# A change to a kernel

A Trainium2 kernel in raw Bass. Each change is traced through the code before it is run; then its result is given, and at the end why.

## The inputs

From the reference program:

~~~python
D_MODEL = 1024
BATCH = 1
SEQ = 256
DEPTH = 2
ATT_HEADS = 8
ATT_HEAD_DIM = 64
ATT_WIDTH = ATT_HEADS * ATT_HEAD_DIM
DILATED_PATTERNS = ((128, 1), (512, 4), (2048, 16))
ATT_BLOCK = 128
ROPE_THETA = 500000.0
ROPE_DIM = ATT_HEAD_DIM // 4
MLSTM_HEADS = 4
MLSTM_HEAD_DIM = 128
MLSTM_WIDTH = MLSTM_HEADS * MLSTM_HEAD_DIM
MLSTM_CHUNK = 64
CONV_WIDTH = 4
FORGET_BIAS = 3.0
D_FF = 4 * D_MODEL
NORM_EPS = 1e-6
COL_AQ = 0
COL_AK = COL_AQ + ATT_WIDTH
COL_AV = COL_AK + ATT_WIDTH
COL_MQ = COL_AV + ATT_WIDTH
COL_MK = COL_MQ + MLSTM_WIDTH
COL_MV = COL_MK + MLSTM_WIDTH
COL_MO = COL_MV + MLSTM_WIDTH
COL_MI = COL_MO + MLSTM_WIDTH
COL_MF = COL_MI + MLSTM_HEADS
COL_GA = COL_MF + MLSTM_HEADS
COL_GB = COL_GA + D_MODEL
D_IN = COL_GB + D_MODEL
N_BRANCH = 4
BRANCH_W = 256
GM_GROUPS = 4
GM_CHUNK = 128
GM_GD = BRANCH_W // GM_GROUPS
POOL_WINDOWS = (2, 4, 8, 16)
POOL_GD = BRANCH_W // len(POOL_WINDOWS)
ATT_HEADS_2 = 4
ATT_HD = BRANCH_W // ATT_HEADS_2
IDX_HD = 32
def setup_inputs(seed=0):
    out = dict(first_inputs(seed))
    for name, value in second_inputs(seed + 1).items():
        if name != "x":
            out[name + "_2"] = value
    return out
def setup_inputs(seed=0):
    import zlib
    import numpy as np
    out = dict(_drawn_inputs(seed))
    spreads = {}
    factors = {'gm_v_g_2': 3.214, 'conv_ln_b_2': 4.981, 'conv_b_2': 3.331, 'conv_ln_g_2': 2.841}
    for name, (base, spread) in spreads.items():
        noise = np.random.default_rng([zlib.crc32(name.encode()), seed]).standard_normal(out[name].shape)
        drawn = base * np.exp(spread * noise) if base else spread * noise
        out[name] = __import__('jax').numpy.asarray(drawn.astype(out[name].dtype))
    for name, factor in factors.items():
        out[name] = (out[name] * factor).astype(out[name].dtype)
    return out
~~~

## The kernel

This version passes the check below. Parts that the changes do not touch are left out, as marked.

~~~python
import math
from contextlib import ExitStack
import numpy as np
import concourse.bass as bass
from concourse import mybir
from concourse.alu_op_type import AluOpType as ALU
F32, F32R, I32 = mybir.dt.float32, mybir.dt.float32r, mybir.dt.int32
ACT = mybir.ActivationFunctionType
AX = mybir.AxisListType
P = 128
SEQ, DM, DEPTH = 256, 1024, 2
TT = SEQ // P
KT = DM // P
CH = 2048
# ... lines 15 to 17 left out
AH, AD = 8, 64
MH, MD = 4, 128
RH = 8
CONV = 4
CA = 63
FF_A = 16
BW, BH, BD = 256, 4, 64
IH, ID = 4, 32
TOPK = 64
TAPS = 31
CB = 99
FF_B = 11
NBR = 4
PA_NORM, PA_MLP, PA_BQK, PA_CW, PA_CB, PA_MN, PA_MG, PA_END = np.cumsum([0, 8, 8, 8, 32, 8, 4, 1])
ROWS_A = 4 * 512 + 8
GATE_COLS = (0, 1024, 512, 1536)
# ... lines 34 to 40 stand in the diff
                          "rstd_ready")}
CARRIED.update(xT_done="qkT_done", uv_done="yaT_done", hT_done="hnT_done", rbc_done="nm_done", up0_done="s_done",
               xH_ready="qkF_ready", x_ready="ya_split", nH_ready="yaH_ready", n_ready="yb_split")
CARRIED.update(s_evicted="t_evicted", s_scaled="conv_ready", glu_ready="convt_ready")
CARRIED.update(gate_evicted="gate_evicted", branch_ready="branch_ready", mixT_done="mixT_done", branch_tile="gates_ready",
               gm_done="den_copied", cdiag_ready="tap_ready", hc_ready="mo_ready", r_stored="r_stored", r_spread="r_spread", y0_ready="qk_summed")
class Signal:
    def __init__(self, sem, per, start=0):
        self.sem, self.per, self.start = sem, per, start
    def at(self, layer, n):
        return layer * self.per + (self.start + n)
# ... lines 52 to 55 left out
        self.sem, self.per, self.n = sem, per, 0
# ... lines 57 to 59 left out
    def at(self, layer, later=0):
        return layer * self.per + (self.n - later)
# ... lines 62 to 79 left out
def rsqrt(dve, ch, layer, y, v, t, done=None):
# ... lines 81 to 95 left out
        ins = dve.scalar_tensor_tensor(y, t, -1.5, y, ALU.add, ALU.mult)
# ... lines 97 to 117 left out
    def upto(self, c):
        while self.next <= c:
            self.split(*self.args, self.next)
            self.next += 1
# ... lines 122 to 131 left out
    for bank, kts in zip(banks, rows):
# ... lines 133 to 139 left out
    for bank, kts in zip(banks, rows):
# ... lines 141 to 145 left out
def f_pair(k, pe, c, bank, count):
# ... lines 147 to 151 left out
        both = k.ps[:, bank + n, :].rearrange("p (s n t) -> p s n t", s=2, t=TT)
# ... lines 153 to 156 left out
    for n in range(2):
        high = in_pairs(k.ps[:, bank + n, 0:SEQ])
        for kt in range(KT):
            end = pe.matmul(high, lo[:, kt, n * P:(n + 1) * P], halves_in_turn(k.aH[:, kt, :]), start=False, stop=kt == KT - 1)
# ... lines 161 to 164 left out
def t_last(k, pe, chunks, out, part_done=None):
    for tt in range(TT):
        for n, (c, act) in enumerate(chunks):
# ... lines 168 to 181 left out
def t_chunk(k, pe, c, kts, cols, act, out, first, end, tile_done=None, between=None, part_done=None, enter=None):
# ... lines 183 to 187 left out
    for tt in range(TT):
        for h in range(max(1, cols // 512)):
            for i, kt in enumerate(kts):
# ... lines 191 to 199 left out
        if tt == 0 and between is not None:
            between()
    ins.then_inc(k.chunk_done, 1)
def t_late(k, pe, c, count, kts, cols, act, out, first, end, between=None, enter=None):
# ... lines 204 to 208 left out
    for tt in range(TT):
        for h in range(max(1, cols // 512)):
            for i, kt in enumerate(kts):
# ... lines 212 to 217 left out
        if tt == 0 and between is not None:
            between()
    pe.wait_ge(k.lo_ready, count)
    for tt in range(TT):
        for h in range(max(1, cols // 512)):
            for i, kt in enumerate(kts):
# ... lines 224 to 226 left out
def last_pair(k, pe, c0, c1, act0, act1, out, part_done, wait1, between):
# ... lines 228 to 244 left out
    if between is not None:
        between()
# ... lines 247 to 253 left out
    ins = act.activation(k.w_hi[s][:, cols], k.raw[:, s, cols], ACT.Copy)
# ... lines 255 to 265 left out
    ins = dve.tensor_tensor(k.w_lo[s][:, cols], k.raw[:, s, cols], k.w_hi[s][:, cols].bitcast(F32), ALU.subtract)
    if h == 1:
        ins.then_inc(k.lo_ready, 1)
def residual(k, dve, st, layer, c, n, scale, parts=((0, 0), (0, 1), (1, 0), (1, 1))):
    for tt, h in parts:
# ... lines 271 to 275 left out
        if scale is None:
            ins = dve.tensor_tensor(x, x, y, ALU.add)
        else:
            ins = dve.scalar_tensor_tensor(x, y, scale[:, tt:tt + 1], x, ALU.mult, ALU.add)
# ... lines 280 to 289 left out
def raw_transpose(k, pe, layer, n, stage):
    for b in range(4):
        if b % 2 == 0:
            pe.wait_ge(k.x_new.sem, k.x_new.at(layer, 4 * n + 3 + b // 2))
        for kk in range(2):
            for tt in range(TT):
                kt = 2 * b + kk
                ins = pe.transpose(k.ps[:, 4 + b, kk * SEQ + tt * P:kk * SEQ + (tt + 1) * P],
                                   k.x[:, tt, kt * P:(kt + 1) * P], k.ident)
        ins.then_inc(k.nT_done.sem, 1)
def high_of(k, act, layer, stage, gain, dst, blocks=range(4)):
    for b in blocks:
        act.wait_ge(k.nT_done.sem, k.nT_done.at(layer, 4 * stage + b + 1))
        for kk in range(2):
            kt = 2 * b + kk
            ins = act.activation(dst[:, kt, :], k.ps[:, 4 + b, kk * SEQ:(kk + 1) * SEQ], ACT.Copy,
                                 scale=gain[:, kt:kt + 1])
        ins.then_inc(k.aH_ready.sem, 1)
def low_of(k, dve, layer, stage, gain, high, dst, blocks=range(4)):
    for b in blocks:
        dve.wait_ge(k.aH_ready.sem, k.aH_ready.at(layer, 4 * stage + b + 1))
        for kk in range(2):
            kt = 2 * b + kk
            ins = dve.scalar_tensor_tensor(dst[:, kt, :], k.ps[:, 4 + b, kk * SEQ:(kk + 1) * SEQ],
                                           gain[:, kt:kt + 1], high[:, kt, :].bitcast(F32),
# ... lines 315 to 318 left out
def first_block(nc, k, d, sems, block):
    with ExitStack() as ctx:
        def sb(name, shape, dt=F32):
            return ctx.enter_context(nc.sbuf_tensor(name, shape, dt))
        def sig(name, per, start=0):
            k.signals[name] = Signal(sems.enter_context(nc.semaphore("a_" + name)), per, start)
            return k.signals[name]
        st = Stream(0, CA)
        consts = k.consts
        k.ident = consts[:, KA_ID:KA_FREQ]
# ... lines 329 to 331 left out
        par = sb("a_par", [P, int(PA_END)])
# ... lines 333 to 339 left out
        R3 = sb("R3", [P, 8 * (SEQ + CONV - 1)])
# ... lines 341 to 345 left out
        z_pad = R3[:, :].rearrange("p (f n) -> p f n", f=8)
        ml_w = [R3[:, 0:MH * SEQ].rearrange("p (h n) -> p h n", h=MH),
                R3[:, MH * SEQ:MH * (SEQ + P)].rearrange("p (h n) -> p h n", h=MH)]
        v_tok = sb("v_tok", [P, TT, AH, AD + 1])
        mv_tok = sb("mv_tok", [P, TT, MH, MD + 1])
        mqk = sb("mqk", [P, 8, SEQ])
        gates = sb("a_gates", [P, 16, SEQ])
        mo = sb("mo", [P, MH, SEQ])
        hn = sb("hn", [P, TT * MH * MD])
        ya = sb("ya", [P, TT * AH * AD])
        hn_v = hn[:, :].rearrange("p (t h d) -> p (t h) d", t=TT, h=MH)
        hn_t = hn[:, :].rearrange("p (t h d) -> p t h d", t=TT, h=MH)
# ... lines 358 to 360 left out
        g_rows = hn[0:MH, :].rearrange("p (a n) -> p a n", a=4)
        forget, fall = hn[32:32 + MH, 0:SEQ], hn[32:32 + MH, SEQ:2 * SEQ]
        ones = sb("ones", [P, SEQ])
        first_use = sb("first_use", [P, 1])
        ml_cols = sb("ml_cols", [P, 2, TT, MH])
        exp_m = sb("exp_m", [P, TT, MH])
        small = sb("small", [P, 6, TT * MH])
# ... lines 368 to 370 left out
        gate_banks, proj_banks, mixed_banks = ((4, 5), (0, 1), (0, 1), (6, 7)), ((2, 3), (0, 1)), ((6, 7), (0, 1))
# ... lines 372 to 402 left out
        half_ready = sig("half_ready", 1)
        x0_loaded, x1_loaded, half0_loaded, half1_loaded = (
            sig("x0_loaded", 0), sig("x1_loaded", 0), sig("half0_loaded", 0), sig("half1_loaded", 0))
        part_high, part_low = sig("part_high", 0), sig("part_low", 0)
        X_PARTS = tuple((tt, b) for tt in range(TT) for b in range(4))
        x_tile = lambda tt, kt: k.ps[:, ((4, 5, 6, 7), (2, 3, 4, 5))[tt][kt // 2], (kt % 2) * P:(kt % 2 + 1) * P]
# ... lines 409 to 415 stand in the diff
        logit_ready = sig("logit_ready", 2)
        sc_done, max_ready, exp_ready = sig("sc_done", 2), sig("max_ready", 2), sig("exp_ready", 2)
        rows_ready, nm_done, epre_ready, et_ready = (
            sig("rows_ready", 1), sig("nm_done", 1), sig("epre_ready", 1), sig("et_ready", 1))
        max_stored, max_spread = sig("max_stored", 16), sig("max_spread", 16)
        s_done, wt_ready, num_done, num_copied = sig("s_done", 1), sig("wt_ready", 1), sig("num_done", 1), sig("num_copied", 1)
# ... lines 422 to 428 left out
        dve_chain = sig("dve_chain", DVE_A)
# ... lines 430 to 454 left out
        def _(pool):
# ... lines 456 to 459 left out
            def spread_max(l):
                pool.wait_ge(rows_ready.sem, rows_ready.at(l, 1))
                pool.dma_start(max_line, hn[0:MH, 2 * SEQ:3 * SEQ]).then_inc(max_stored.sem, 16)
# ... lines 463 to 477 left out
            for l in range(1, DEPTH):
# ... lines 479 to 487 left out
                pool.dma_start(par[:, :], d.par_a[l * P:(l + 1) * P, :]).then_inc(par_loaded.sem, 16)
# ... lines 489 to 522 left out
        def _(act):
            act.dma_start(par[:, :], d.par_a[0:P, :]).then_inc(par0_loaded.sem, 16)
# ... lines 525 to 527 left out
            def x_part_high(tt, b):
                act.wait_ge(k.nT_done.sem, 4 * tt + b + 1)
                for kt in (2 * b, 2 * b + 1):
                    ins = act.activation(k.aH[:, kt, tt * P:(tt + 1) * P], x_tile(tt, kt), ACT.Copy,
                                         scale=par[:, PA_NORM + kt:PA_NORM + kt + 1])
# ... lines 533 to 550 left out
            for l in range(DEPTH):
                high = Splitter(first_high_split, k, act, st, l, 2)
                if l == 0:
                    first_high()
                else:
                    square_sum(k, act, l, 0, 0, junk)
                    act.wait_ge(par_loaded.sem, par_loaded.at(l, 16))
                    high_of(k, act, l, 0, par[:, PA_NORM:PA_MLP], k.aH)
                high.upto(2)
# ... lines 560 to 568 left out
                high.upto(6)
# ... lines 570 to 574 left out
                high.upto(9)
                act.wait_ge(gate_ready.sem, gate_ready.at(l, 1))
                act.activation(fall, fall, ACT.Exp, scale=-1.0).then_inc(gexp_ready.sem, 1)
                act.wait_ge(gexp_ready.sem, gexp_ready.at(l, 1))
                act.activation(fall, fall, ACT.Ln, bias=1.0).then_inc(gexp_ready.sem, 1)
                high.upto(11)
                for b in range(4):
                    act.wait_ge(qkT_done.sem, qkT_done.at(l, b + 1))
                    act.activation(qkF[:, 2 * b:2 * b + 2, :].rearrange("p f n -> p (f n)"), k.ps[:, 4 + b, :],
                                   ACT.Copy).then_inc(qkF_ready.sem, 1)
                def conv_tanh(j):
# ... lines 586 to 598 stand in the diff
                        ins = act.activation(logit[qt][:, h, :], logit[qt][:, h, :], ACT.Exp,
                                             bias=rmax[:, qt, h:h + 1], scale=AD ** -0.5,
                                             accum_out=rsum[:, qt, h:h + 1])
                    ins.then_inc(exp_ready.sem, 1)
                def gate_tanh(g):
                    act.wait_ge(gate_evicted.sem, gate_evicted.at(l, 2 * g + 2))
                    v = gates[:, 4 * g:4 * g + 4, :].rearrange("p f n -> p (f n)")
                    act.activation(v, v, ACT.Tanh, scale=0.5).then_inc(gates_ready.sem, 1)
                high.upto(16)
                conv_tanh(1)
                high.upto(17)
                act.wait_ge(epre_ready.sem, epre_ready.at(l, 1))
                for s in range(TT):
                    for h in range(MH):
                        act.activation(ml_w[s][:, h, :], ml_w[s][:, h, :], ACT.Exp, bias=ml_cols[:, 0, s, h:h + 1])
                act.activation(exp_m[:, :, :], ml_cols[:, 1], ACT.Exp, scale=-1.0).then_inc(et_ready.sem, 1)
                high.upto(18)
                act.wait_ge(mo_evicted.sem, mo_evicted.at(l, 2))
                act.activation(mo[:, :, :].rearrange("p f n -> p (f n)"), mo[:, :, :].rearrange("p f n -> p (f n)"), ACT.Tanh,
                               scale=0.5).then_inc(mo_ready.sem, 1)
# ... lines 619 to 623 left out
                high.upto(19)
                soft(0)
                high.upto(20)
                def weights_T(i):
                    act.wait_ge(pT_done.sem, pT_done.at(l, i + 1))
                    for n, b in enumerate(((4, 5), (6, 7), (2, 3))[i]):
# ... lines 630 to 639 left out
                high.upto(21)
# ... lines 641 to 644 left out
                high.upto(22)
                act.wait_ge(hnT_done.sem, hnT_done.at(l, 1))
                for h in range(MH):
                    ins = act.activation(yH[:, 4 + h, :], k.ps[:, 2 + h // 2, (h % 2) * SEQ:(h % 2 + 1) * SEQ], ACT.Copy,
                                         scale=par[:, PA_MN + h:PA_MN + h + 1])
                ins.then_inc(ybH_ready.sem, 1)
                high.upto(23)
# ... lines 652 to 656 left out
                high.upto(25)
                gate_tanh(3)
                for h in range(2):
                    high.upto((27, 30)[h])
                    for b in range(2):
                        i = 2 * h + b
                        act.wait_ge(mixT_done.sem, mixT_done.at(l, i + 1))
                        act.activation(nH[:, 2 * i:2 * i + 2, :].rearrange("p f n -> p (f n)"), k.ps[:, mixed_banks[h][b], :],
                                       ACT.Copy, scale=0.5).then_inc(mixH_ready.sem, 1)
                high.upto(FFC)
                square_sum(k, act, l, 1, 0, junk)
                high.upto(FFC + 1)
                high_of(k, act, l, 1, par[:, PA_MLP:PA_BQK], k.aH, range(2))
                square_sum(k, act, l, 1, 1, junk)
                high.upto(FFC + 2)
# ... lines 672 to 692 left out
        def _(dve):
# ... lines 694 to 725 left out
            def x_part_low(tt, b):
                dve.wait_ge(k.aH_ready.sem, X_PARTS.index((tt, b)) + 1)
                for kt in (2 * b, 2 * b + 1):
                    cols = slice(tt * P, (tt + 1) * P)
                    ins = dve.scalar_tensor_tensor(k.aL[:, kt, cols], x_tile(tt, kt), par[:, PA_NORM + kt:PA_NORM + kt + 1],
# ... lines 731 to 757 left out
            for l in range(DEPTH):
                low = Splitter(first_low_split, k, dve, st, l, 2 if l == 0 else 1)
                before, ch = ch, Chain(dve_chain.sem, DVE_A)
# ... lines 761 to 764 left out
                else:
                    dve.wait_ge(par_loaded.sem, par_loaded.at(l, 16))
                    low_of(k, dve, l, 0, par[:, PA_NORM:PA_MLP], k.aH, k.aL)
# ... lines 768 to 770 left out
                taps, qk_bias = par[:, PA_CW:PA_CB].rearrange("p (t f) -> p f t", t=CONV), par[:, PA_BQK:PA_CW]
                dve.tensor_scalar(z_pad[:, :, 0:CONV - 1], last(qk_bias, CONV - 1), -1.0, None, ALU.mult).then_inc(ch.sem, ch.one())
                dve.tensor_reduce(small[:, 0, :], taps, AX.X, ALU.add).then_inc(ch.sem, ch.one())
# ... lines 774 to 776 left out
                dve.tensor_tensor(par[:, PA_CB:PA_MN], par[:, PA_CB:PA_MN], small[:, 0, :], ALU.add).then_inc(ch.sem, ch.one())
                dve.tensor_scalar(par[:, PA_MN:PA_MG], par[:, PA_MN:PA_MG], 0.5, None, ALU.mult).then_inc(half_ready.sem, 1)
                dve.wait_ge(row_loaded.sem, row_loaded.at(l, 16))
                b_row, a_row, negM, m_row = (g_rows[:, i, :] for i in range(4))
                for n in range(4):
# ... lines 782 to 792 left out
                    if n == 1:
# ... lines 794 to 797 left out
                        for tt in range(TT):
                            q1, q2 = qk_tok[:, tt, :, 0:RH], qk_tok[:, tt, :, RH:2 * RH]
                            cs, sn = mid(cos[:, tt, :], 2 * AH), mid(sin[:, tt, :], 2 * AH)
                            for i, (a, b) in enumerate(((q1, cs), (q2, sn), (q2, cs), (q1, sn))):
# ... lines 802 to 809 left out
                    if n == 2:
# ... lines 811 to 813 left out
                        by_high, by_low = (hn[0:32 + MH, i * SEQ:(i + 1) * SEQ] for i in (2, 3))
                        dve.tensor_reduce(by_high, k.ps[0:32 + MH, GATE_BANK, :].rearrange("p (a n) -> p n a", a=2), AX.X, ALU.add)\
                           .then_inc(ch.sem, ch.one())
                        dve.tensor_tensor(by_low.rearrange("p (t n) -> p t n", t=TT), k.ps[64:96 + MH, GATE_BANK, 0:SEQ].rearrange("p (t n) -> p t n", t=TT),
                                          r_tokens[64:96 + MH], ALU.mult).then_inc(ch.sem, ch.one())
                        dve.wait_ge(ch.sem, ch.at(l, 1))
                        high_tokens = by_high.rearrange("p (t n) -> p t n", t=TT)
                        dve.tensor_tensor(high_tokens, high_tokens, r_tokens[0:32 + MH], ALU.mult).then_inc(ch.sem, ch.one())
                        dve.wait_ge(ch.sem, ch.at(l))
                        gate_bias = par[:, PA_MG:PA_END]
                        dve.scalar_tensor_tensor(forget, by_high[32:32 + MH], gate_bias[32:32 + MH], by_low[32:32 + MH], ALU.add, ALU.add)\
                           .then_inc(ch.sem, ch.one())
                        dve.scalar_tensor_tensor(a_row, by_high[0:MH], gate_bias[0:MH], by_low[0:MH], ALU.add, ALU.add)\
# ... lines 827 to 830 left out
                        one4 = ones[0:MH, :]
# ... lines 832 to 842 left out
                        dve.tensor_tensor(m_row, m_row, b_row, ALU.add).then_inc(rows_ready.sem, 1)
                def conv_out(i):
                    dve.wait_ge(k.chunk_done, st.results(l, 9 + i))
                    z = z_pad[:, 2 * i:2 * i + 2, CONV - 1:].rearrange("p f (t n) -> p f t n", t=TT)
                    r_both = r_tokens.unsqueeze(1).broadcast_to([P, 2, TT, P])
                    sum_halves(dve, z_pad[:, 2 * i:2 * i + 2, CONV - 1:], k, qk_banks[i])\
# ... lines 849 to 873 stand in the diff
                    dve.scalar_tensor_tensor(v, ya[:, :], 1.0, v, ALU.add, ALU.mult).then_inc(mqk_ready.sem, 1)
# ... lines 875 to 882 stand in the diff
                low.upto(14)
                def masked(qt):
                    dve.wait_ge(sc_done.sem, sc_done.at(l, 2 - qt))
                    n = (qt + 1) * P
                    lo, banks = (0, slice(2, 4)) if qt == 0 else (P, slice(4, 8))
                    src = k.ps[:, banks, :].rearrange("p b (h n) -> p (b h) n", n=n)
                    dve.tensor_tensor(logit[qt], src, mid(att_add[:, lo:lo + n], AH), ALU.add).then_inc(logit_ready.sem, 1)
                def row_max(qt):
                    dve.wait_ge(logit_ready.sem, logit_ready.at(l, 2 - qt))
                    dve.tensor_reduce(rmax[:, qt, :], logit[qt], AX.X, ALU.max).then_inc(ch.sem, ch.one())
# ... lines 893 to 900 stand in the diff
                dve.wait_ge(conv_ready.sem, conv_ready.at(l, 2))
                conv_silu(1)
                dve.wait_ge(nm_done.sem, nm_done.at(l, 1))
                dve.tensor_copy(ml_cols[:, :, :, :].rearrange("p a t h -> p (a t h)"), k.ps[:, 6, 0:2 * TT * MH]).then_inc(ch.sem, ch.one())
                dve.wait_ge(max_spread.sem, max_spread.at(l, 16))
                dve.tensor_tensor(ml_w[0], max_rows, mid(ml_add[:, 0:SEQ], MH), ALU.add).then_inc(ch.sem, ch.one())
                dve.tensor_tensor(ml_w[1], max_rows[:, :, P:SEQ], mid(ml_add[:, SEQ:SEQ + P], MH), ALU.add).then_inc(epre_ready.sem, 1)
# ... lines 908 to 917 left out
                scale = MD ** -0.5 / 4
                dve.scalar_tensor_tensor(ml_w[0], k.ps[:, 2:4, :].rearrange("p b (h n) -> p (b h) n", n=SEQ),
                                               scale, ml_w[0], ALU.mult, ALU.mult).then_inc(ch.sem, ch.one())
                dve.scalar_tensor_tensor(ml_w[1], k.ps[:, 7, :].rearrange("p (h n) -> p h n", n=P),
                                         scale, ml_w[1], ALU.mult, ALU.mult).then_inc(wt_ready.sem, 1)
# ... lines 923 to 926 left out
                def gate_out(g):
                    dve.wait_ge(k.chunk_done, st.results(l, 16 + 2 * g))
                    for tt in range(TT):
                        dve.scalar_tensor_tensor(gate_tile(g, tt), k.ps[:, gate_banks[g][tt], :], k.rstd[:, tt:tt + 1], bias_rows(g),
# ... lines 931 to 944 left out
                sq = R3[:, 0:TT * MH * MD].rearrange("p (g d) -> p g d", d=MD)
# ... lines 946 to 974 left out
                for h in range(MH):
                    ins = dve.scalar_tensor_tensor(yL[:, 4 + h, :], k.ps[:, 2 + h // 2, (h % 2) * SEQ:(h % 2 + 1) * SEQ],
                                                   par[:, PA_MN + h:PA_MN + h + 1], yH[:, 4 + h, :].bitcast(F32),
# ... lines 978 to 1023 left out
                mlp_gain = par[:, PA_MLP:PA_BQK]
# ... lines 1025 to 1074 left out
                assert ch.n == DVE_A, ch.n
        @block.tensor
        def _(pe):
# ... lines 1078 to 1083 left out
            def x_transpose(tt):
                pe.wait_ge((x0_loaded, x1_loaded)[tt].sem, 16)
                for kt in range(KT):
                    if (tt, kt) == (1, 4):
                        pe.wait_ge(k.a_ready.sem, X_PARTS.index((0, 1)) + 1)
                    ins = pe.transpose(x_tile(tt, kt), k.x[:, tt, kt * P:(kt + 1) * P], k.ident)
                    if kt % 2 == 1:
                        ins.then_inc(k.nT_done.sem, 1)
            def first_chunk(half):
                hi = k.w_hi[half].rearrange("p (k n) -> p k n", k=4)
                lo = k.w_lo[half].rearrange("p (k n) -> p k n", k=4)
                for tt in range(TT):
                    for i in range(4):
                        kt = 4 * half + i
                        if kt % 2 == 0:
                            pe.wait_ge(k.a_ready.sem, X_PARTS.index((tt, kt // 2)) + 1)
                        if tt == 0:
# ... lines 1101 to 1104 left out
                            elif kt in (3, 6):
                                pe.wait_ge(k.lo_ready, st.count(0, half))
# ... lines 1107 to 1111 left out
            def x_next():
                for h in range(2):
                    pe.wait_ge(k.x_new.sem, k.x_new.at(DEPTH, h + 1))
                    for i, bank in ((0, 4), (1, 2)) if h == 0 else ((2, 5), (3, 3)):
                        for kk in range(2):
                            kt = 2 * i + kk
                            ins = pe.transpose(k.ps[:, bank, kk * P:(kk + 1) * P], k.x[:, 0, kt * P:(kt + 1) * P], k.ident)
# ... lines 1119 to 1123 left out
            for l in range(DEPTH):
# ... lines 1125 to 1131 left out
                for n in range(4):
# ... lines 1133 to 1138 left out
                    for half in range(2):
                        c = 2 * n + half + n // 3
                        def enter(pair):
                            pe.wait_ge(k.a_ready.sem, k.a_ready.at(l, 2 * c + pair + 1))
                        if (l, n) == (0, 0):
                            first_chunk(half)
# ... lines 1145 to 1147 left out
                        if half == 0 and n >= 2:
                            pe.wait_ge(t_evicted.sem, t_evicted.at(l, n - 1))
                        t_late(k, pe, c, st.count(l, c), range(4 * half, 4 * half + 4), 512, aop,
                                lambda tt, h: k.ps[:, 2 * (n % 2) + tt, :], half == 0, half == 1,
# ... lines 1152 to 1154 left out
                for b in range(4):
                    for n in range(2):
                        for tt in range(TT):
                            f = 2 * b + n
                            ins = pe.transpose(k.ps[:, 4 + b, n * SEQ + tt * P:n * SEQ + (tt + 1) * P], qk_tok[:, tt, 2 * f:2 * f + 2, :].rearrange("p h d -> p (h d)"), k.ident)
# ... lines 1160 to 1169 left out
                def out_gate(half):
                    c = 13 + half
                    t_late(k, pe, c, st.count(l, c), range(4 * half, 4 * half + 4), 512, aop,
                           lambda tt, h: k.ps[:, tt, :], half == 0, half == 1)
                pe.wait_ge(f_evicted.sem, f_evicted.at(l, 2))
                out_gate(0)
                pe.wait_ge(f_evicted.sem, f_evicted.at(l, 4))
                for qt in (1, 0):
                    n = (qt + 1) * P
                    for h in range(AH):
                        j, e = head_slot(h)
                        if qt == 0:
                            out = k.ps[:, 2 + e, j * P:(j + 1) * P]
                        else:
                            out = k.ps[:, 4 + 2 * e + j // 2, (j % 2) * SEQ:(j % 2 + 1) * SEQ]
                        rows_ = slice(e * AD, (e + 1) * AD)
                        ins = pe.matmul(out, qkF[rows_, j, qt * P:(qt + 1) * P], qkF[rows_, 4 + j, 0:n],
# ... lines 1187 to 1207 stand in the diff
                    pe.matmul(k.ps[:, 2 + h // 2, (h % 2) * SEQ:(h % 2 + 1) * SEQ], mqk[:, 4 + h, 0:P], mqk[:, h, :],
                              start=True, stop=True)
                for h in range(MH):
                    ins = pe.matmul(k.ps[:, 7, h * P:(h + 1) * P], mqk[:, 4 + h, P:SEQ], mqk[:, h, P:SEQ],
                                    start=True, stop=True)
                ins.then_inc(s_done.sem, 1)
                gate(1)
                pe.wait_ge(wt_ready.sem, wt_ready.at(l, 1))
                for h in range(MH):
# ... lines 1217 to 1221 left out
                gate(2)
                def weights_T(i):
                    for n, b in enumerate(((4, 5), (6, 7), (2, 3))[i]):
                        for s in range(4):
# ... lines 1226 to 1230 left out
                            ins = pe.transpose(k.ps[:, b, s * P:(s + 1) * P], src, k.ident)
                    ins.then_inc(pT_done.sem, 1)
                gate(3)
# ... lines 1234 to 1240 left out
                gate(4)
# ... lines 1242 to 1250 left out
                for h in range(MH):
                    for tt in range(TT):
                        ins = pe.transpose(k.ps[:, 2 + h // 2, (h % 2) * SEQ + tt * P:(h % 2) * SEQ + (tt + 1) * P], hn_v[:, tt * MH + h, :], k.ident)
                ins.then_inc(hnT_done.sem, 1)
                gate(5)
                gate(6)
                gate(7)
                def mixed_transpose(h):
                    pe.wait_ge(mix_ready.sem, mix_ready.at(l, 2 * h + 2))
                    for b, bank in enumerate(mixed_banks[h]):
                        for kk in range(2):
                            for tt in range(TT):
                                ins = pe.transpose(k.ps[:, bank, kk * SEQ + tt * P:kk * SEQ + (tt + 1) * P],
                                                   mixed[h][tt][:, (2 * b + kk) * P:(2 * b + kk + 1) * P], k.ident)
# ... lines 1265 to 1282 left out
                for i in range(2):
# ... lines 1284 to 1287 left out
                    t_late(k, pe, c, st.count(l, c), range(2 * i, 2 * i + 2), DM, aop, t_out, i == 0, False,
                           between=(lambda: wait_mixed(1)) if i == 0 else None)
# ... lines 1290 to 1352 left out
def second_block(nc, k, d, sems, block):
    with ExitStack() as ctx:
        def sb(name, shape, dt=F32):
            return ctx.enter_context(nc.sbuf_tensor(name, shape, dt))
        def sig(name, per, start=0):
            if name in CARRIED:
                s = k.signals[CARRIED[name]]
                return Signal(s.sem, per, s.at(DEPTH, 0) + start)
            return Signal(sems.enter_context(nc.semaphore("b_" + name)), per, start)
        st = Stream(DEPTH * CA, CB)
        consts = k.consts
        k.ident = consts[:, KB_ID:KB_ADD]
# ... lines 1365 to 1368 left out
        par = k.par_b
        wi = par[:, PB_WI:PB_WS].rearrange("p (k n) -> p k n", k=KT)
        ws = par[:, PB_WS:PB_PW].rearrange("p (g n) -> p g n", g=4)
        pw = par[:, PB_PW:PB_FW].rearrange("p (j n) -> p j n", j=2)
# ... lines 1373 to 1375 left out
        bias = sb("bias", [P, BH, 3 * P])
# ... lines 1377 to 1454 left out
        f_evicted, hc_ready, conv_done, pool_ready, taps_ready, conv_rest = (
            sig("f_evicted", 2), sig("hc_ready", 1), sig("conv_done", 1), sig("pool_ready", 1),
# ... lines 1457 to 1495 left out
        def norm_gain(n):
            lo = (PB_N1, PB_NM, PB_N2)[n]
            return par[:, lo:lo + 8]
# ... lines 1499 to 1521 left out
        def _(pool):
# ... lines 1523 to 1525 left out
            for h in range(BH):
                j, e = head_slot(h)
                for qt in range(TT):
# ... lines 1529 to 1532 left out
                    pool.dma_start(bias[:, 2 * e + j, lo:lo + n], skew).then_inc(bias_moved.sem, 16)
# ... lines 1534 to 1543 left out
            pool.tensor_tensor(norm_gain(0), norm_gain(0), par[:, PB_FW:PB_END], ALU.mult).then_inc(gain_ready.sem, 1)
# ... lines 1545 to 1558 left out
            for l in range(DEPTH):
# ... lines 1560 to 1570 left out
                taps = par[:, PB_DW:PB_CB]
                pool.tensor_scalar(taps, taps, 0.5, None, ALU.mult).then_inc(taps_ready.sem, 1)
# ... lines 1573 to 1580 left out
                def weigh(t):
                    for f in range(2):
                        w = par[:, PB_DW + 2 * t + f:PB_DW + 2 * t + f + 1]
# ... lines 1584 to 1643 left out
                if l + 1 < DEPTH:
                    pool.wait_ge(x_ready.sem, x_ready.at(l, 24))
                    pool.dma_start(par[:, :], d.par_b[(l + 1) * P:(l + 2) * P, :]).then_inc(par_loaded.sem, 16)
# ... lines 1647 to 1665 left out
        def _(act):
# ... lines 1667 to 1685 left out
            def mlp(l, f, after):
                base = (l * 2 + f) * FF_B
                first = F0[f]
                for tt in range(TT):
# ... lines 1690 to 1694 left out
                    act.activation(hid_r[:, 0, tt * BW:(tt + 1) * BW], k.ps[:, 2 * tt, 0:BW], ACT.Silu,
                                   scale=rho[:, tt:tt + 1]).then_inc(silu0_ready.sem if tt == 0 else silu_ready.sem, 1)
# ... lines 1697 to 1705 left out
                if (l, f) == (0, 0):
                    act.wait_ge(first_root.sem, 1)
                    for tt in range(TT):
                        act.activation(k.x[:, tt, :], k.x[:, tt, :], ACT.Copy, scale=first_r[:, tt:tt + 1]).then_inc(first_x.sem, 1)
# ... lines 1710 to 1752 left out
            for l in range(DEPTH):
                high = Splitter(second_high_split, k, act, st, l, AHEAD_HIGH)
# ... lines 1755 to 1784 left out
                ins.then_inc(f_evicted.sem, 1)
# ... lines 1786 to 1788 left out
                act.activation(flat(conv_y[:, :, :]), flat(conv_y[:, :, :]), ACT.Tanh, scale=0.5).then_inc(glu_ready.sem, 1)
# ... lines 1790 to 1798 left out
                act.activation(by_tile(qkF[:, 0:2, :]), k.ps[:, mixed_bank[7], :].rearrange("p (f n t) -> p f t n", f=2, t=TT), ACT.Copy).then_inc(f_evicted.sem, 1)
                high.upto(M0 + 11)
                def gate_in(i):
                    if i % 2 == 1:
                        g = i // 2
                        act.wait_ge(k.chunk_done, st.results(l, G0 + i))
                        for tt in range(TT):
                            act.activation(gates_t[:, tt, g // 2, g % 2, :], k.ps[:, (6, 0)[g % 2] + tt, :], ACT.Tanh,
                                           scale=half_rho[:, tt:tt + 1])\
                               .then_inc(gate_evicted.sem, 1)
                    high.upto(G0 + i + 3)
                def soft(qt):
                    act.wait_ge(max_ready.sem, max_ready.at(l, 2 - qt))
                    n, lo = (P, 0) if qt == 0 else (2 * P, P)
                    for h in range(BH):
                        ins = act.activation(logit[:, h, lo:lo + n], logit[:, h, lo:lo + n], ACT.Exp,
                                             bias=rmax[:, qt, h:h + 1], accum_out=rsum[:, qt, h:h + 1])
# ... lines 1816 to 1844 left out
                for f in range(2):
                    ins = act.activation(conv_y[:, f, :], k.ps[:, 5, f * SEQ:(f + 1) * SEQ], ACT.Identity,
                                         scale=par[:, PB_LG + f:PB_LG + f + 1], bias=par[:, PB_LB + f:PB_LB + f + 1])
                ins.then_inc(ln_ready.sem, 1)
                act.wait_ge(ln_ready.sem, ln_ready.at(l, 1))
                act.activation(flat(xc[:, :, :]), flat(conv_y[:, :, :]), ACT.Tanh, scale=0.5).then_inc(lt_ready.sem, 1)
                act.wait_ge(y3_ready.sem, y3_ready.at(l, 1))
                act.activation(flat(yH[:, 6:8, :]), flat(conv_y[:, :, :]), ACT.Copy, scale=0.5).then_inc(y3H_ready.sem, 1)
                act.wait_ge(pmm_done.sem, pmm_done.at(l, 1))
                for g in range(4):
                    j, e = g // 2, g % 2
                    half = slice(e * 64, (e + 1) * 64)
                    ins = act.activation(yH[half, 2 + j, :], k.ps[half, 4 - e, j * SEQ:(j + 1) * SEQ], ACT.Copy,
                                         scale=par[half, PB_PS + j:PB_PS + j + 1])
# ... lines 1859 to 1881 left out
        def _(dve):
# ... lines 1883 to 1944 left out
            def mlp(l, low, f):
# ... lines 1946 to 1963 left out
                def scale(j, trips=0, q=0):
# ... lines 1965 to 2004 left out
            for l in range(DEPTH):
# ... lines 2006 to 2054 left out
                dve.wait_ge(f_evicted.sem, f_evicted.at(l, 1))
# ... lines 2056 to 2212 left out
                for g in range(4):
                    j, e = g // 2, g % 2
                    half = slice(e * 64, (e + 1) * 64)
# ... lines 2216 to 2280 left out
        def _(pe):
# ... lines 2282 to 2293 left out
            def t_pair(c0, c1, act0, act1, wait1, between):
                last_pair(k, pe, c0, c1, act0, act1, t_out, part_done, wait1, between)
            def mlp(l, f):
# ... lines 2297 to 2339 left out
                def down(j, trips=0, q=0):
# ... lines 2341 to 2343 left out
                    t_late(k, pe, down_chunk(f, j), st.count(l, down_chunk(f, j), trips), range(2), DM, hid(j), t_out, j == 0, False,
                            between=wait_first_b if j == 0 else None)
# ... lines 2346 to 2368 left out
            for l in range(DEPTH):
# ... lines 2370 to 2418 left out
                def gate(i, between=None):
                    g, half = (i - 9) // 2, (i - 9) % 2
                    if half == 0 and g == 0:
                        pe.wait_ge(rel_ready.sem, rel_ready.at(l, 1))
                    elif half == 0 and g == 1:
                        pe.wait_ge(s_scaled.sem, s_scaled.at(l, 5))
                    elif half == 0:
                        pe.wait_ge(gate_evicted.sem, gate_evicted.at(l, 2 * (g - 1)))
                    t_late(k, pe, M0 + i, st.count(l, M0 + i), range(4 * half, 4 * half + 4), 512, aop,
                           lambda tt, h: k.ps[:, (6, 0)[g % 2] + tt, :], half == 0, half == 1, between=between)
# ... lines 2429 to 2467 left out
                pe.wait_ge(f_evicted.sem, f_evicted.at(l, 2))
# ... lines 2469 to 2499 left out
                for g in range(4):
                    j, e = g // 2, g % 2
                    half = slice(e * 64, (e + 1) * 64)
# ... lines 2503 to 2555 left out
                for i in range(2):
                    pe.wait_ge(mix_split.sem, mix_split.at(l, i + 1))
                    t_late(k, pe, WO + i, st.count(l, WO + i), range(2 * i, 2 * i + 2), DM, aop, t_out, i == 0, False,
                           between=(lambda: mixed_transpose(1)) if i == 1 else None)
# ... lines 2560 to 2569 left out
    k.ps = ctx.enter_context(nc.psum_tensor("ps", [P, 8, 512], F32))
# ... lines 2571 to 2590 left out
    k.hi_ready, k.lo_ready, k.chunk_done, k.stored, k.half_high = (
        ctx.enter_context(nc.semaphore(n)) for n in ("hi_ready", "lo_ready", "chunk_done", "stored", "half_high"))
# ... lines 2593 to 2596 left out
    mult = sum(((dist >= 0) & (dist % r == 0) & (dist // r <= w // r)).astype(np.float32)
               for w, r in ((128, 1), (512, 4), (2048, 16)))
    add = np.where(mult > 0, np.log(np.maximum(mult, 1).astype(np.float64)) * AD ** 0.5, NEG).astype(np.float32)
# ... lines 2600 to 2613 left out
def pack_first(a, l):
# ... lines 2615 to 2618 left out
    gate = np.zeros((P, CH), np.float32)
# ... lines 2620 to 2637 left out
    par = columns(a["norm_mix_w"][l], a["norm_mlp_w"][l], b[1536:2560],
                  a["conv_w"][l].reshape(-1), a["conv_b"][l], a["mlstm_norm_w"][l])
    par = np.concatenate([par, gate_b], axis=1)
# ... lines 2641 to 2669 left out
def pack_second(a, l):
# ... lines 2671 to 2685 left out
    par = np.concatenate([
# ... lines 2687 to 2735 left out
~~~

## The check

Each version is built for the chip and then run in the instruction-level simulator with its race detector on. The run must end, and the outputs must be finite and agree with the reference within bounds. A version can fail by a data race, a semaphore race, a deadlock, NaN or inf, wrong values, a read of memory that it has not written, or a refusal by the build. The simulator fills memory that was never written with NaN and refuses most reads of bytes that still belong to an earlier tile.

## Change 1, to the kernel above

~~~diff
--- before.py
+++ after.py
@@ -34,7 +34,7 @@
 KA_ID, KA_FREQ, KA_ADD, KA_CAUS, KA_END = np.cumsum([0, P, RH, 3 * P, 3 * P])
 KB_ID, KB_ADD, KB_CNT, KB_TRI, KB_ONE, KB_END = np.cumsum([0, P, 3 * P, 2 * SEQ, P, P])
 AHEAD_HIGH, AHEAD_LOW = 2, 1
-DVE_A = 103
+DVE_A = 99
 WARM, FILL = 4, 3
 CARRIED = {n: n for n in ("sc_done", "pT_done", "pT_ready", "max_ready", "exp_ready", "mix_ready", "mixH_ready",
                           "mix_split", "f_evicted", "part_done", "nT_done", "ss_ready", "half_ready",
@@ -409,7 +409,7 @@
         t_evicted, f_evicted = sig("t_evicted", 4), sig("f_evicted", 4)
         gate_evicted, gates_ready, branch_ready, mixT_done, den_copied, tap_ready = (
             sig("gate_evicted", 8), sig("gates_ready", 4), sig("branch_ready", 8), sig("mixT_done", 4), sig("den_copied", 1),
-            sig("tap_ready", 1))
+            sig("tap_ready", 2))
         qkT_done, qkF_ready = sig("qkT_done", 4), sig("qkF_ready", 4)
         conv_ready, convt_ready, mqk_ready = sig("conv_ready", 2), sig("convt_ready", 2), sig("mqk_ready", 2)
         gate_ready, gexp_ready = sig("gate_ready", 1), sig("gexp_ready", 2)
@@ -586,13 +586,17 @@
                     act.wait_ge(conv_ready.sem, conv_ready.at(l, j + 1))
                     act.activation(ya[:, :], mqk[:, 4 * j:4 * j + 4, :].rearrange("p f n -> p (f n)"),
                                    ACT.Tanh, scale=0.5).then_inc(convt_ready.sem, 1)
+                def first_tap(j):
+                    act.wait_ge(f_evicted.sem, f_evicted.at(l, 2 * j + 2))
+                    for f in range(4 * j, 4 * j + 4):
+                        ins = act.activation(mqk[:, f, :], z_pad[:, f, 0:SEQ], ACT.Identity,
+                                             bias=par[:, PA_CB + f:PA_CB + f + 1], scale=par[:, PA_CW + f:PA_CW + f + 1])
+                    ins.then_inc(tap_ready.sem, 1)
+                high.upto(13)
+                first_tap(0)
                 high.upto(14)
                 conv_tanh(0)
-                act.wait_ge(f_evicted.sem, f_evicted.at(l, 4))
-                for f in range(4, 8):
-                    ins = act.activation(mqk[:, f, :], z_pad[:, f, 0:SEQ], ACT.Identity,
-                                         bias=par[:, PA_CB + f:PA_CB + f + 1], scale=par[:, PA_CW + f:PA_CW + f + 1])
-                ins.then_inc(tap_ready.sem, 1)
+                first_tap(1)
                 def soft(qt):
                     act.wait_ge(max_ready.sem, max_ready.at(l, 2 - qt))
                     for h in range(AH):
@@ -849,25 +853,18 @@
                        .then_inc(qk_summed.sem, 1)
                     dve.wait_ge(qk_summed.sem, qk_summed.at(l, i + 1))
                     dve.tensor_tensor(z, z, r_both, ALU.mult).then_inc(f_evicted.sem, 1)
-                def conv(j, taps=range(CONV)):
-                    if 0 in taps:
-                        dve.wait_ge(f_evicted.sem, f_evicted.at(l, 2 * j + 2))
-                    dve.wait_ge(ch.sem, ch.at(l))
-                    for t in taps:
+                def conv(j):
+                    dve.wait_ge(tap_ready.sem, tap_ready.at(l, j + 1))
+                    for t in range(1, CONV):
                         for f in range(4 * j, 4 * j + 4):
                             w = par[:, PA_CW + 8 * t + f:PA_CW + 8 * t + f + 1]
                             z = z_pad[:, f, t:t + SEQ]
-                            if t == 0:
-                                ins = dve.tensor_scalar(mqk[:, f, :], z, w, par[:, PA_CB + f:PA_CB + f + 1],
-                                                        ALU.mult, ALU.add)
-                            else:
-                                ins = dve.scalar_tensor_tensor(mqk[:, f, :], z, w, mqk[:, f, :], ALU.mult, ALU.add)
+                            ins = dve.scalar_tensor_tensor(mqk[:, f, :], z, w, mqk[:, f, :], ALU.mult, ALU.add)
                             if t < CONV - 1 or f < 4 * j + 3:
                                 ins.then_inc(ch.sem, ch.one())
                         if t < CONV - 1:
                             dve.wait_ge(ch.sem, ch.at(l))
-                    if CONV - 1 in taps:
-                        ins.then_inc(conv_ready.sem, 1)
+                    ins.then_inc(conv_ready.sem, 1)
                 def conv_silu(j):
                     dve.wait_ge(convt_ready.sem, convt_ready.at(l, j + 1))
                     v = mqk[:, 4 * j:4 * j + 4, :].rearrange("p f n -> p (f n)")
@@ -875,8 +872,8 @@
                 conv_out(0)
                 low.upto(12)
                 conv_out(1)
+                low.upto(13)
                 conv(0)
-                low.upto(13)
                 conv_out(2)
                 conv_out(3)
                 conv_silu(0)
@@ -893,8 +890,7 @@
                     dve.wait_ge(ch.sem, ch.at(l))
                     dve.tensor_scalar(rmax[:, qt, :], rmax[:, qt, :], -(AD ** -0.5), None, ALU.mult).then_inc(max_ready.sem, 1)
                 dve.wait_ge(const_loaded.sem, const_loaded.at(0, 16))
-                dve.wait_ge(tap_ready.sem, tap_ready.at(l, 1))
-                conv(1, range(1, CONV))
+                conv(1)
                 masked(1)
                 low.upto(15)
                 masked(0)
@@ -1187,21 +1183,22 @@
                                         start=True, stop=True)
                     ins.then_inc(sc_done.sem, 1)
                 out_gate(1)
-                pe.wait_ge(rows_ready.sem, rows_ready.at(l, 1))
-                pe.wait_ge(logit_ready.sem, logit_ready.at(l, 1))
-                for i, row in enumerate((1, 3)):
-                    for tt in range(TT):
-                        ins = pe.transpose(k.ps[:, 6, (2 * i + tt) * MH:(2 * i + tt + 1) * MH], g_rows[:, row, tt * P:(tt + 1) * P], k.ident[0:MH, 0:MH])
-                ins.then_inc(nm_done.sem, 1)
-                def gate(i):
+                def row_columns():
+                    pe.wait_ge(rows_ready.sem, rows_ready.at(l, 1))
+                    pe.wait_ge(logit_ready.sem, logit_ready.at(l, 1))
+                    for i, row in enumerate((1, 3)):
+                        for tt in range(TT):
+                            ins = pe.transpose(k.ps[:, 6, (2 * i + tt) * MH:(2 * i + tt + 1) * MH], g_rows[:, row, tt * P:(tt + 1) * P], k.ident[0:MH, 0:MH])
+                    ins.then_inc(nm_done.sem, 1)
+                def gate(i, between=None):
                     g, half, c = i // 2, i % 2, 15 + i
                     if i == 2:
                         pe.wait_ge(mo_evicted.sem, mo_evicted.at(l, 2))
                     elif i == 4:
                         pe.wait_ge(gate_evicted.sem, gate_evicted.at(l, 4))
                     t_late(k, pe, c, st.count(l, c), range(4 * half, 4 * half + 4), 512, aop,
-                           lambda tt, h: k.ps[:, gate_banks[g][tt], :], half == 0, half == 1)
-                gate(0)
+                           lambda tt, h: k.ps[:, gate_banks[g][tt], :], half == 0, half == 1, between=between)
+                gate(0, row_columns)
                 pe.wait_ge(mqk_ready.sem, mqk_ready.at(l, 2))
                 pe.wait_ge(logit_ready.sem, logit_ready.at(l, 2))
                 for h in range(MH):
~~~

### Trace

1. The diff, in order.
 - `DVE_A` goes from 103 to 99.
 - `tap_ready` goes from 1 to 2 per layer.
 - ACT gains `first_tap(j)`: wait on `f_evicted`, four Identity activations from `z_pad` into `mqk`, one `tap_ready` increment. `first_tap(0)` stands after `high.upto(13)`, and `first_tap(1)` replaces the inline block.
 - DVE `conv(j)` drops tap 0, its `f_evicted` wait and its opening chain wait. It waits on `tap_ready` instead.
 - `low.upto(13)` moves ahead of `conv(0)`, and `conv(1)` loses the separate `tap_ready` wait.
 - PE puts the `nm_done` transposes (bank 6) with their waits on `rows_ready` and `logit_ready` into `row_columns`, which `gate(0)` takes as `between`. `gate(0)` writes banks 4 and 5.

2. Chain count. The old `conv(0)` gave 4 increments for each of t = 0, 1, 2 and 3 for t = 3, which is 15. The new one gives 4 + 4 + 3 = 11. `conv(1)` gave 11 and still does. The difference is 4, and 103 - 4 = 99, so `assert ch.n == DVE_A` holds.

3. `tap_ready` values. Layer 0 waits for 1 and 2, layer 1 for 3 and 4. ACT increments twice per layer. The second block carries `cdiag_ready="tap_ready"` with start `s.at(DEPTH, 0)` = 4, which is the total reached. Closed.

4. Does ACT read `z_pad` and `PA_CB` before DVE has finished them? The pads and the `PA_CB` add come before the `n` loop, each with a chain increment. At n = 2, DVE executes `dve.wait_ge(ch.sem, ch.at(l, 1))` and later `ch.at(l)`, which cover all earlier chain writes. `conv_out(0)` and `conv_out(1)` follow, and their multiplies raise `f_evicted` to 2, the value `first_tap(0)` waits for. The removed opening chain wait is thus covered for these bytes. For j = 1 the value is 4, after `conv_out(3)`.

5. Operands. Tap 0 uses columns `PA_CW + f`, f = 0..3 and then 4..7, as `[P, 1]` scale and bias. The Trainium skill's ScalarE page gives `func(scale * in + bias)`, the same affine as the old multiply-then-add. Input and output are 256 columns wide in SBUF. Legal.

6. Are `conv`'s reads ordered? DVE waits for `tap_ready` 1, raised by ACT after it saw `f_evicted` 2, so both the `mqk` writes and the `z_pad` multiplies are behind it. The increment sits on the fourth activation, and the ScalarE queue is strict FIFO. Taps 1, 2 and 3 rewrite `mqk` with `dve.wait_ge(ch.sem, ch.at(l))` between t values. The later overlay of `z_pad` by `ml_w` is written by DVE after `conv(1)`, hence after `tap_ready` 2. Closed.

7. Could the new ACT-to-DVE dependency close a cycle? `conv(0)` needs `first_tap(0)`, which needs `high.upto(13)` and `conv_out(1)`. DVE runs `low.upto(12)`, `conv_out(1)` and `low.upto(13)` before it stops on `tap_ready`. High 13 already had to be ready for `low.upto(13)` before `conv_out(2)` in the old order. The slot waits inside the splitters are left out, but nothing printed makes high 13 depend on `conv_out(2)`. `high.upto(14)` and `conv_tanh(0)` then follow, and `conv_silu(0)` waits for them as before. No cycle appears in the printed lines.

8. PE hunk: what did the moved wait protect? Before, PE ran `out_gate(1)`, then `pe.wait_ge(logit_ready.sem, logit_ready.at(l, 1))`, then the transposes, then `gate(0)`. `logit_ready` 1 comes from `masked(1)`, whose source is `k.ps[:, banks, :]` with `banks = slice(4, 8)`: banks 4, 5, 6 and 7. They hold the qt = 1 scores at bank `4 + 2 * e + j // 2`. The wait therefore freed bank 6 for the transposes and also banks 4 and 5 for `gate(0)`.

9. When does `between` run? `t_late` loops `for tt in range(TT)`, then h, then the kts, and calls `if tt == 0 and between is not None: between()` after the tt = 0 matmuls. For `gate(0)`: g = 0, half = 0, c = 15, kts 0..3, `gate_banks[0]` = (4, 5), first = True. At tt = 0 the high products go to bank 4. Only then does `row_columns` wait for `logit_ready` 1. At tt = 1 bank 5 is written after the wait. So bank 5 and bank 6 stay protected and bank 4 does not.

10. Could another wait order the bank 4 writes behind `masked(1)`? `out_gate(1)` needs low chunk 14, but DVE runs `low.upto(14)` before `conv(1)` and `masked(1)`. High chunk 15 comes from ACT's `high.upto(16)`, after `conv_tanh(0)` and `first_tap(1)`, which need only `conv_ready` 1 and `f_evicted` 4, both raised before `masked(1)`. Low 15 comes after `masked(1)`, but `pe.wait_ge(k.lo_ready, count)` stands after the whole first tt loop. `rows_ready` is inside `row_columns`, too late as well. The omitted head of `t_late` cannot be read, but the printed `lo_ready` wait stands at the late position, and `gate` passes no `enter`.

11. One schedule: PE finishes the qt = 1 scores and `out_gate(1)`, while DVE is in the 12 operations of `conv(1)`. ACT has passed `first_tap(1)` and splits chunk 15. PE issues the first chunk 15 matmul to bank 4, columns 0..511, all 128 partitions. `masked(1)` has yet to read that bank, or is reading it. The Trainium skill's PSUM page says a TensorE write and a VectorE read on one bank and quadrant at once raise `PSUM_COLLISION`, and that accesses must be guarded by bank. If the write lands first, the scores of two slots are also overwritten.

12. The rest of the PE hunk: `nm_done` is still raised once per layer before the rest of `gate(0)`, and low 15 is not needed for it. Bank 6 is written by transposes between two open groups in banks 4 and 5, so it clears no bits of theirs. `masked(0)` and banks 2 and 3 keep their `logit_ready` 2 wait ahead of the mLSTM score matmuls.

13. Weighing: the ACT and DVE halves of the change close on counts and order. The PE half leaves the bank 4 write of `gate(0)` unordered against the bank 4 read of `masked(1)`, in both layers. A race detector should report this even where timing spares the values. The forecast is a data race on PSUM bank 4, ahead of any value comparison.

Verdict before the run: it fails with a data race (chance of passing: 4 in 100).

### Result

The version failed with a data race.

~~~text
PsumBankConflict: PSUM bank conflict (core 0): DVE READ(ps) and the earlier PE WRITE(ps) both use PSUM bank 4, partitions 0-31, and nothing orders them: the earlier instruction is PE instruction #432 and engine DVE is only synchronized with PE instructions through #399.
Prior Instruction I-2531 :  PE Matmult wait:S[hi_ready]>=16 out=[dt.float32@ps_set+2048:[[4096, 128], [1, 512]]] in=[dt.float32r@w_hi_set+2080:[[6176, 128], [1, 256], [256, 2]], dt.float32r@a_set:[[4096, 128], [1, 128]]] start_tensor_calc=True stop_tensor_calc=False tile_size=(128, 128) tile_position=(0, 0) 
Current Instruction I-1119 : DVE TensorTensor wait:S[a_sc_done]>=1 out=[dt.float32@R1_set+1024:[[3072, 128], [1, 2048]]] in=[dt.float32@ps_set+2048:[[4096, 128], [1, 2048]], dt.float32@consts_set+264:[[1792, 128], [0, 8], [1, 256]]] op=AluOpType.add  update:S[a_logit_ready]++1
~~~

## Trying a fix

Step 9 found it: the `ps_set+2048` Matmult I-2531 (PE #432, `hi_ready` 16) is `gate(0)`'s bank 4 write; I-1119 is `masked(1)`, synchronized only through #399. `logit_ready` 1 must precede all of `gate(0)`, so its wait leaves `row_columns`; no other `gate` call passes `between`.

~~~diff
--- before.py
+++ after.py
@@ -1186,5 +1186,4 @@
                 def row_columns():
                     pe.wait_ge(rows_ready.sem, rows_ready.at(l, 1))
-                    pe.wait_ge(logit_ready.sem, logit_ready.at(l, 1))
                     for i, row in enumerate((1, 3)):
                         for tt in range(TT):
@@ -1199,4 +1198,5 @@
                     t_late(k, pe, c, st.count(l, c), range(4 * half, 4 * half + 4), 512, aop,
                            lambda tt, h: k.ps[:, gate_banks[g][tt], :], half == 0, half == 1, between=between)
+                pe.wait_ge(logit_ready.sem, logit_ready.at(l, 1))
                 gate(0, row_columns)
                 pe.wait_ge(mqk_ready.sem, mqk_ready.at(l, 2))
~~~

PE now waits for `masked(1)` before its first write to banks 4 and 5, and the bank 6 transposes inside `gate(0)` follow the same wait. `masked(1)` needs `sc_done` 1 and `conv(1)`, neither of which needs `gate(0)`, so no cycle appears. No count changes. The remaining risk is a later fault that the first one hid: the ACT taps, layer 1, or left-out lines around the open groups. That risk looks small. Chance of passing: 90 in 100.

The patched version passed the check.

The patched version passed, in the simulator and not on a chip, which bears out the cause. The patch cures it and keeps the taps on ACT and the transposes inside `gate(0)`; only the `logit_ready` 1 wait no longer overlaps `gate(0)`'s first matmuls. "its first write to banks 4 and 5" should name `gate(0)`'s: the scores wrote them earlier. "no other `gate` call passes `between`" holds for `first_block`; the second block's calls are left out, so there it is a guess.

## Why change 1 failed

The rule comes from the Trainium skill's PSUM page: two engines on one PSUM bank and quadrant must be ordered, whichever of them reads. The earlier kernel was protected because the wait stood in PE's queue before `gate(0)`.

A chip would be at risk too: overlapping accesses raise `PSUM_COLLISION` and corrupt reads, and a write landing first replaces unread scores. How often that happens was not run.

The trace in hindsight. The forecast of a data race was right. Steps 8 to 10 decided it.

Step 12 is false in "between two open groups in banks 4 and 5": when `between` runs, only bank 4's group is open, and bank 5 first gets its matmuls at tt = 1, as step 9 says. Step 5 is false in giving the columns `PA_CW + f` as both scale and bias: they are the scale, and the bias is `PA_CB + f`.

Steps 7 and 10 rested partly on left-out lines: the splitters' slot waits and the head of `t_late`. The failing run settles the second, since the reported matmul was unordered with the DVE read. The patched version keeps the ACT and DVE half as changed and ran to its end, so no deadlock and no other fault that the check sees came from what steps 2 to 7 cover. That run tests them together and no hunk alone.

To carry over. When a wait moves into a callback such as `between`, list everything that the wait was guarding for later instructions on that engine, PSUM banks and SBUF bytes alike. Then check which of it the host loop uses before it calls the callback, and whether another wait still orders that use.
